# A change to a kernel

A Trainium2 kernel in raw Bass. Each change is traced through the code before it is run; then its result is given, and at the end why.

## The inputs

From the reference program:

~~~python
D_MODEL = 1024
BATCH = 1
SEQ = 128
DEPTH = 2
DEC_BATCH = 1
DEC_SEQ = 512
PAST_LEN = 128
GRID_W = 64
D_SSM = 1024
HEAD_DIM_SSM = 64
N_HEADS_SSM = D_SSM // HEAD_DIM_SSM
N_GROUPS_SSM = 4
D_STATE = 128
D_CONV = 5
SSD_CHUNK = 128
CONV_DIM = D_SSM + 2 * N_GROUPS_SSM * D_STATE
D_GMLP = 1024
N_GROUPS_GMLP = 8
GMLP_GROUP_DIM = D_GMLP // N_GROUPS_GMLP
GMLP_CHUNK = 128
IN_SIZES = (CONV_DIM, D_SSM, 2 * N_HEADS_SSM, D_GMLP, D_GMLP, D_GMLP, D_MODEL, D_MODEL)
D_IN = CONV_DIM + D_SSM + 2 * N_HEADS_SSM + 3 * D_GMLP + 2 * D_MODEL
EPS = 1e-6
kernel_name = 'hybrid_ssd_gmlp_diffusion_step'
_drawn_inputs = setup_inputs
def setup_inputs(seed: int = 0) -> dict:
    key = jax.random.key(seed)
    ks = jax.random.split(key, 24)
    nrm = jax.random.normal
    f32 = jnp.float32
    dt_lo = CONV_DIM + D_SSM
    dt_hi = dt_lo + 2 * N_HEADS_SSM
    w_in = nrm(ks[5], (DEPTH, D_MODEL, D_IN), f32) * D_MODEL ** -0.5
    w_in = w_in.at[:, :, dt_lo:dt_hi].multiply(0.1)
    dt_init = jnp.exp(jax.random.uniform(ks[8], (DEPTH, 2, N_HEADS_SSM), f32,
                                         np.log(1e-3), np.log(1e-1)))
    dt_bias = dt_init + jnp.log(-jnp.expm1(-dt_init))
    return {
        'x_prompt': nrm(ks[0], (BATCH, SEQ, D_MODEL), f32),
        'x_sample': nrm(ks[1], (DEC_BATCH, DEC_SEQ, D_MODEL), f32),
        'state_ssm': 0.5 * nrm(ks[2], (DEC_BATCH, DEPTH, 2, N_HEADS_SSM, HEAD_DIM_SSM, D_STATE), f32),
        'c': nrm(ks[3], (DEC_BATCH, D_MODEL), f32),
        'c_ctx': nrm(ks[4], (D_MODEL,), f32),
        'w_ada': nrm(ks[6], (DEPTH, D_MODEL, 3 * D_MODEL), f32) * 0.5 * D_MODEL ** -0.5,
        'b_ada': 0.01 * nrm(ks[7], (DEPTH, 3 * D_MODEL), f32),
        'norm_w': 1.0 + 0.1 * nrm(ks[9], (DEPTH, D_MODEL), f32),
        'w_in': w_in,
        'conv_w': nrm(ks[10], (DEPTH, D_CONV, CONV_DIM), f32) * D_CONV ** -0.5,
        'conv_b': 0.01 * nrm(ks[11], (DEPTH, CONV_DIM), f32),
        'dt_bias': dt_bias,
        'a_log': jnp.log(jax.random.uniform(ks[12], (DEPTH, 2, N_HEADS_SSM), f32, 1.0, 16.0)),
        'd_skip': 1.0 + 0.1 * nrm(ks[13], (DEPTH, N_HEADS_SSM), f32),
        'ssm_norm_w': 1.0 + 0.1 * nrm(ks[14], (DEPTH, D_SSM), f32),
        'w_out_m': nrm(ks[15], (DEPTH, D_SSM, D_MODEL), f32) * D_SSM ** -0.5,
        'sgu_ln_w': 1.0 + 0.1 * nrm(ks[16], (DEPTH, D_GMLP), f32),
        'sgu_ln_b': 0.1 * nrm(ks[17], (DEPTH, D_GMLP), f32),
        'w_sp': nrm(ks[18], (DEPTH, N_GROUPS_GMLP, GMLP_CHUNK, GMLP_CHUNK), f32) * GMLP_CHUNK ** -0.5,
        'b_sp': 1.0 + 0.1 * nrm(ks[19], (DEPTH, N_GROUPS_GMLP, GMLP_CHUNK), f32),
        'w_out_g': nrm(ks[20], (DEPTH, D_GMLP, D_MODEL), f32) * D_GMLP ** -0.5,
        'w_out': nrm(ks[21], (DEPTH, D_MODEL, D_MODEL), f32) * D_MODEL ** -0.5,
        'final_norm_w': 1.0 + 0.1 * nrm(ks[22], (D_MODEL,), f32),
    }
def setup_inputs(seed=0):
    import zlib
    import numpy as np
    out = dict(_drawn_inputs(seed))
    spreads = {}
    factors = {'conv_b': 2.886,
     'd_skip': 12.576,
     'sgu_ln_w': 5.518,
     'sgu_ln_b': 4.897,
     'b_sp': 5.325,
     'ssm_norm_w': 2.768}
    for name, (base, spread) in spreads.items():
        noise = np.random.default_rng([zlib.crc32(name.encode()), seed]).standard_normal(out[name].shape)
        drawn = base * np.exp(spread * noise) if base else spread * noise
        out[name] = __import__('jax').numpy.asarray(drawn.astype(out[name].dtype))
    for name, factor in factors.items():
        out[name] = (out[name] * factor).astype(out[name].dtype)
    return out
~~~

## The kernel

This version passes the check below. Parts that the changes do not touch are left out, as marked.

~~~python
from contextlib import ExitStack
import concourse.bass as bass
from concourse import mybir
P = 128
DEPTH, DM = 2, 1024
KC = DM // P
CTX, LAT = 128, 512
TOK = CTX + LAT
HALF = TOK // 2
GW, GH = 64, LAT // 64
NCH = TOK // P
NH, HD, NG = 16, 64, 4
HPG = NH // NG
GC = HPG * HD
TAPS = 5
PAD = TAPS // 2
CW = CTX + PAD + LAT
LAT0 = CTX + PAD
RAW = CW + 2 * PAD
PITCH = (RAW + 7) // 8 * 8
NCONV = 16
EPS = 1e-6
N_TILES = 1 + NCONV + 8 + 16 + 8 + 32 + 8
DT_AT = 1
# ... lines 25 to 27 left out
T_UZ, T_G, T_ZM, T_M, T_OUT = 25, 41, 57, 65, 81
# ... lines 29 to 50 left out
A_UNITS = [(c, g) for g in range(NG) for c in range(NCH)]
B_UNITS = [(c, g) for c in range(NCH) for g in range(NG)]
NU = len(A_UNITS)
# ... lines 54 to 60 left out
STANDS = sorted([(at, "a", n) for n, at in enumerate(A_AT)] + [(at, "x", n) for n, at in enumerate(X_AT)]
                + [(at, "v", n) for n, at in enumerate(VT_AT)] + [(PBB_AT, "pbb", 0)]
                + [(at, "sp", n) for n, at in enumerate(SP_AT)] + [(at, "b", n) for n, at in enumerate(B_AT)])
TPS = [(what, n) for at, what, n in STANDS if what in ("x", "v")]
def stands(p):
    return [(at[1], what, n) for at, what, n in STANDS if at[0] == p]
def tp_no(what, n):
    return TPS.index((what, n)) + 1
# ... lines 69 to 75 stand in the diff
def ada_step(L, p):
    return ADA_BASE[L] + ADA_AT[L].index(p + 1) if p + 1 in ADA_AT[L] else None
def order_act():
    out = [(8 * (T_UZ + n + 1), "uz", n) for n in range(16)] + [(8 * (T_G + 2 * j + 1), "glg", j) for j in range(8)]
    out += [(8 * p + k + 0.5, what, n) for (p, k), what, n in STANDS if p > T_UZ and what in ("a", "b")]
    out += [(8 * 28 + 4, "root", 0)] + [(8 * p + k + 5, "yghi", j) for j, (p, k) in enumerate(SP_AT)]
# ... lines 82 to 93 left out
class Chain:
    def __init__(self, eng, sem):
        self.eng, self.sem, self.n = eng, sem, 0
    def mark(self, ins):
        ins.then_inc(self.sem, 1)
        self.n += 1
        return self.n
    def wait(self, n=None):
        self.eng.wait_ge(self.sem, self.n if n is None else n)
    def link(self, ins):
        self.mark(ins)
        self.wait()
def build(nc, xT, wts, wada, cT, bada, normw, finalw, ssmw, convw, dtb, alog, dskip, lnw, lnb,
# ... lines 107 to 112 stand in the diff
        pos[0] += (nbytes + 31) // 32 * 32
        assert pos[0] <= nc.sbuf_usable_end, pos[0]
        return at
    def place(name, shape, at, dt=F32):
        return nc.alloc_sbuf_tensor_at(name, shape, dt, offset=at)
# ... lines 118 to 122 left out
    ACTB = KC * TOK * 4
# ... lines 124 to 129 left out
    w_lo = new("w_lo", [P, 2, KC * P], F32R)
    r_v = region(ACTB)
# ... lines 132 to 137 stand in the diff
    uz = place("uz", [P, KC, TOK], r_uz)
    yg_lo = place("yg_lo", [P, KC, TOK], r_uz, F32R)
    mga = place("mga", [P, KC, TOK], r_uz)
    r_r = region(ACTB)
    mh_hi = place("mh_hi", [P, KC, TOK], r_r, F32R)
    r_x = region(ACTB)
    x_tok = place("x_tok", [P, NCH, DM], r_x)
# ... lines 145 to 149 left out
    r_t = region(ACTB)
    ym_hi = place("ym_hi", [P, KC, TOK], r_t, F32R)
    raw = place("raw", [P, 2, PITCH], r_t)
    cv = place("cv", [P, 2, PITCH], r_t + 8 * PITCH)
    cvt = place("cvt", [P, PITCH], r_t + 16 * PITCH)
    xo = place("xo", [P, 2, PITCH], r_t + 20 * PITCH)
    scp = place("scp", [P, KC, 32], r_t + 20 * PITCH)
    dmat = place("dmat", [P, 2, HPG, P], r_t)
# ... lines 158 to 164 stand in the diff
    ctx_st = place("ctx_st", [P, 2 * GC], r_t + 18432)
    r_wp = region(8 * DM)
    ada_st = place("ada_st", [P, 2, 2, 512], r_wp)
    ada_pre = place("ada_pre", [P, 4 * NF - 1, 2, 512], r_v)
    r_c = region(5 * TOK * 4)
    c_buf = [place(f"c_buf{i}", [P, TOK], r_c + i * TOK * 4) for i in range(5)]
    xw = place("xw", [P, 2, 2, HPG, HD], r_c + 2 * TOK * 4)
    bt = place("bt", [P, 2, P], r_c + 2 * TOK * 4 + 4096)
    dtx = place("dtx", [P, 4, NCH, 32], r_uz)
    cum_bc = [place(f"cum_bc{i}", [P, 2, HPG, P], at) for i, at in enumerate((r_t + 4096, r_c + 2 * TOK * 4))]
    r_a0, r_a1 = region(4096), region(4096)
    ada_row = place("ada_row", [P, 2, 512], r_a1)
    ada_acc = [place(f"ada_acc{i}", [P, 2, 512], at) for i, at in enumerate((r_a0, r_a1))]
# ... lines 178 to 188 stand in the diff
    ident = new("ident", [P, P])
    ones = new("ones", [P, P])
# ... lines 191 to 203 left out
    dskip_sb = new("dskip_sb", [P, DEPTH, NH])
# ... lines 205 to 212 left out
    lnb_sb = new("lnb_sb", [P, KC])
# ... lines 214 to 216 left out
    X = [ctx.enter_context(nc.psum_tensor(f"X{i}", [P, 512], F32)) for i in range(4)]
    def sem(name):
        return ctx.enter_context(nc.semaphore(name))
    w_landed = [sem("w_landed0"), sem("w_landed1")]
    w_split, tile_done, w_go = sem("w_split"), sem("tile_done"), sem("w_go")
# ... lines 222 to 239 left out
    cumT_mm, cum_ready, ex_arg, ex_ready = sem("cumT_mm"), sem("cum_ready"), sem("ex_arg"), sem("ex_ready")
    pads_ready, cv_ready, cvt_ready, conv_done = sem("pads_ready"), sem("cv_ready"), sem("cvt_ready"), sem("conv_done")
    tp_ready, tp_out, ln_ready = sem("tp_ready"), sem("tp_out"), sem("ln_ready")
    bt_mm, bt_ready, xw_ready, s_mm, s_out = sem("bt_mm"), sem("bt_ready"), sem("xw_ready"), sem("s_mm"), sem("s_out")
# ... lines 244 to 254 stand in the diff
    part_ready, part_out, sum_ready = sem("part_ready"), sem("part_out"), sem("sum_ready")
# ... lines 256 to 261 stand in the diff
    def ada_first(n):
        return ada_pre[:, n, :, :] if n < 4 * NF - 1 else ada_st[:, 0, :, :]
# ... lines 264 to 271 left out
    def xcols(pair, c):
        return pair[1][:, 0:P] if c == 0 else pair[0][:, P * (c - 1):P * c]
# ... lines 274 to 281 left out
    def _(sp):
        def weight(t, slot):
            src = wts[t // N_TILES * N_TILES + weight_at(t % N_TILES), :, :]
            sp.dma_start(w_st[:, slot, :], src).then_inc(w_landed[slot], 16)
        def ada(n):
            if n >= 2:
                sp.wait_ge(ada_used, n - 1)
            L, q, hf = JOBS_LATER[n // 4]
            sp.dma_start(ada_st[:, n % 2, :, :], wada[L, q, hf, n % 4, :, :, :]).then_inc(ada_in[n % 2], 16)
        def load_consts():
            for dst, src in ((convw_sb, convw), (dtb_sb, dtb), (ea, alog), (finalw_sb, finalw), (ssmw_sb, ssmw),
                             (dskip_sb, dskip), (lnw_sb, lnw)):
                dst = dst[0:32] if dst is dtb_sb else dst[:]
                sp.dma_start(dst, src).then_inc(consts_in, 16)
        sp.dma_start(c_sb[:, :, :], cT).then_inc(c_in, 16)
        sp.dma_start(xr[:, 0:KC // 2, :], xT[:, 0:KC // 2, :]).then_inc(x_half, 16)
        sp.dma_start(xr[:, KC // 2:KC, :], xT[:, KC // 2:KC, :]).then_inc(x_in, 16)
        sp.dma_start(bada_sb[:, :, :], bada).then_inc(norm_in, 16)
        sp.dma_start(normw_sb[:, :, :], normw).then_inc(norm_in, 16)
        for n in range(4 * NF):
            L, q, hf = JOBS_FIRST[n // 4]
            sp.dma_start(ada_first(n), wada[L, q, hf, n % 4, :, :, :]).then_inc(pre_in[n // 2], 16)
# ... lines 304 to 306 left out
        for t in range(2, DEPTH * N_TILES):
            L, p = divmod(t, N_TILES)
            sp.wait_ge(w_split, WQ * (t - 1))
            weight(t, t % 2)
            j = (p - T_G - 5) // 2
# ... lines 312 to 317 stand in the diff
                    sp.wait_ge(half, 16 * KC // 2 * (L + 1))
                sp.dma_start(mga[:, :, :], mga_dram).then_inc(mga_in, 16)
# ... lines 320 to 326 stand in the diff
            sp.dma_start(yT[:, k, :], xr[:, k, :]).then_inc(out_done, 16)
        sp.wait_ge(out_done, 16 * KC)
        sp.wait_ge(st_stored, 32 * NG * DEPTH)
        sp.wait_ge(x_stored, 16)
    @block.gpsimd
    def _(pool):
        own = Chain(pool, s_pool)
# ... lines 334 to 347 left out
        def split(slot, landed, done):
            pool.wait_ge(w_landed[slot], landed)
            if done is not None:
                pool.wait_ge(tile_done, done)
# ... lines 352 to 355 left out
        def split_lo(slot, q, n):
            cols = quarter(slot, q)
            pool.wait_ge(s_pool, n)
            nc.gpsimd.tensor_tensor(w_lo[:, slot, cols], w_st[:, slot, cols], f(w_hi[:, slot, cols]),
                                    ALU.subtract).then_inc(w_split, 1)
# ... lines 361 to 377 left out
    def _(pe):
        mm = nc.tensor.matmul
        def tile(t, hi, lo, ready=None, hooks=(), more=0):
            if t >= 2:
                pe.wait_ge(acc_free[t % 2], t // 2)
            for k in range(KC):
                last = chunk(t, k, hi, lo, ready, more)
                if k == KC - 1:
                    last.then_inc(tile_done, 1)
# ... lines 387 to 411 left out
        def dt_tile(t, hi, lo, more=0):
            pe.wait_ge(dtw_ready, t // N_TILES + 1)
# ... lines 414 to 448 left out
        def first_mm(n):
            pe.wait_ge(sc_ready, 1)
            at = 4 * n
# ... lines 452 to 488 left out
        def last_tile(t, hi, lo):
            pe.wait_ge(acc_free[t % 2], t // 2)
            a, s = acc_of(t), t % 2
            for part, (c0, c1) in enumerate(LAST):
                rows = slice(P * c0, P * c1)
# ... lines 494 to 506 left out
                last.then_inc((last_half, tile_done)[part], 1)
# ... lines 508 to 543 left out
        def dt_cums2(L):
            pe.wait_ge(tm_ready, L + 1)
            mm(X[3][:, 0:80], tri[:, 0, :], tm[:, :, 32:48], start=True, stop=True)
            mm(X[3][:, 80:160], tri[:, 1, :], tm[:, :, 48:64], start=True, stop=True)
            mm(X[3][:, 160:320], ones[:, :], tm[:, :, 32:64], start=True, stop=True)
            for d in range(2):
# ... lines 550 to 555 stand in the diff
                c, g = A_UNITS[a - 1]
                n = NU * L + a
                pe.wait_ge(bt_ready, n)
# ... lines 559 to 565 left out
            if a < NU:
# ... lines 567 to 570 left out
                nc.tensor.transpose(X[2][:, 0:P], bc[:, g, off:off + P], ident[:, :]).then_inc(bt_mm, 1)
        def b_burst(L, b):
            base = NU * L
            if b >= 2:
# ... lines 575 to 577 left out
                pe.wait_ge(m_ready, base + u + 1)
                if u > 0:
                    pe.wait_ge(y_out, base + u)
                if u == HPG:
                    pe.wait_ge(scan_done, L + 1)
# ... lines 583 to 597 stand in the diff
                c, g = B_UNITS[b]
                off = chunk_off(c)
                if b == 0:
                    pe.wait_ge(s_out, NU * (L + 1))
# ... lines 602 to 612 left out
        def spatial(L, g):
            if g == 0:
                pe.wait_ge(ln_ready, NCH * (L + 1))
                pe.wait_ge(pbb_ready, L + 1)
            else:
                pe.wait_ge(sp_used, 8 * L + g)
            for c in range(NCH):
# ... lines 620 to 633 stand in the diff
        first_mm(0)
        stat_mm(0)
# ... lines 636 to 641 left out
        for L in range(DEPTH):
# ... lines 643 to 666 left out
            for p in range(1 if L > 0 else DT_AT + 1, T_G):
# ... lines 668 to 671 left out
                rows, more = ((p_hi, p_lo), 2) if raw_rows else (h, 0)
# ... lines 673 to 679 left out
            for j in range(8):
                p = T_G + 2 * j
                tile(T0 + p, *h, hooks=within(p))
                tile(T0 + p + 1, yg_hi, yg_lo, ready=(yghi_ready, yg_ready, L) if j == 0 else None,
# ... lines 684 to 690 stand in the diff
                if j == 0:
                    stat_mm(2 * L + 1)
                if p in JOB_AT[L]:
                    job_mm(JOB_AT[L][p])
                tile(T0 + p + 1, ym_hi, ym_lo, ready=(ymhi_ready, ym_ready, L) if j == 0 else None,
# ... lines 696 to 705 left out
    def _(act):
        own = Chain(act, s_act)
        A = nc.scalar.activation
        def free(t, ins):
            ins.then_inc(acc_free[t % 2], 1)
        def pieces(a, dst_ctx, dst_lat, L, parts=P):
            n0 = (HALF - CTX) // GW
            if L % 2 == 0:
                lat = dst_lat.rearrange("p (r w) -> p r w", w=GW)
            else:
                lat = dst_lat.rearrange("p (w r) -> p r w", r=GH)
# ... lines 717 to 719 left out
        def root(n):
            if n % 2 == 1 or n == 0:
                act.wait_ge(stat_ready, n + 1)
                A(rst[:, 0, :], X[0][:, 0:NCH], ACT.Sqrt, scale=1.0 / DM, bias=eps_sb[:, 0:1]).then_inc(root_ready, 1)
# ... lines 724 to 726 left out
        def part_copy(n):
            act.wait_ge(part_ready, n // 2)
            A(rst[:, 0, :], X[0][:, 0:NCH], ACT.Copy).then_inc(part_out, 1)
        def rs_copy(n):
            act.wait_ge(rbc_ready, n + 1)
            A(c_buf[4][:, CTX:TOK], X[0][:, :], ACT.Copy)
            A(c_buf[4][:, 0:CTX], X[1][:, 0:P], ACT.Copy).then_inc(rs_ready, 1)
        def warm_root():
            own.link(A(warm[:, :], eps_sb[:, :], ACT.Sqrt))
        def square(n, k, src):
# ... lines 737 to 740 left out
            A(c_buf[2 + k % 2][:, :], src, ACT.Square).then_inc(sq_ready, 1)
# ... lines 742 to 761 left out
        for L in range(DEPTH):
# ... lines 763 to 768 left out
            def dt_exp():
                act.wait_ge(dte_arg, L + 1)
                A(dtx[:, 0, :, :], dtx[:, 0, :, :], ACT.Exp, scale=-1.0).then_inc(dte_ready, 1)
# ... lines 772 to 783 left out
            if L == 0:
# ... lines 785 to 794 left out
                A(ea[:, :], ea[:, :], ACT.Exp).then_inc(ea_ready, 1)
# ... lines 796 to 813 left out
            def a_copies(a):
                if a > 0:
# ... lines 816 to 819 left out
                    if c == 0:
                        if g > 0 or L > 0:
                            act.wait_ge(st_stored, 32 * (NG * L + g))
# ... lines 823 to 838 left out
                    A(bt[:, a % 2, :], X[2][:, 0:P], ACT.Copy).then_inc(bt_ready, 1)
            def x_copy(j):
# ... lines 841 to 846 stand in the diff
                n = NCONV * L + i
                act.wait_ge(cv_ready, n + 1)
# ... lines 849 to 859 left out
            for p in range(T_UZ):
                t = T0 + p
                if L == 0 or p >= RAWT:
                    act.wait_ge(tile_done, t + 1)
# ... lines 864 to 910 left out
                if i == (4, 5)[L]:
                    act.wait_ge(cum_ready, L + 1)
                    for d in range(2):
                        act.dma_start(cum_dram[L, NH * d:NH * (d + 1), :], cum_t[32 * d:32 * d + NH, :])\
# ... lines 915 to 920 stand in the diff
                    act.dma_start(states[0][:, :], h0[L, 0, :, :]).then_inc(st_in, 16)
                    act.dma_start(states[2 * (NCH - 2) + 1][:, :], h0[L, 1, :, :]).then_inc(st_in, 16)
# ... lines 923 to 930 left out
            def load_cum(b):
                c, g = B_UNITS[b]
                for d in range(2):
                    h = NH * d + HPG * g
# ... lines 935 to 940 stand in the diff
                elif what == "root":
                    act.wait_ge(vvar, L + 1)
                    A(rv[:, :, :], mv[:, :, 1:2], ACT.Sqrt, bias=eps_sb[:, 0:1]).then_inc(vroot, 1)
                elif what == "yghi":
                    act.wait_ge(ya_ready, 8 * L + n + 1)
                    A(yg_hi[:, n, :], c_buf[4][:, :], ACT.Copy).then_inc(yghi_ready, 1)
                elif what == "uz":
                    t = T0 + T_UZ + n
                    act.wait_ge(tile_done, t + 1)
                    if n % 2 == 0:
                        free(t, A(halves(uz[:, n // 2, :]), acc_of(t)[:, :, 0:HALF], ACT.Gelu_apprx_tanh))
                    else:
                        if n > 1:
                            evacuated(act, t - 2)
# ... lines 955 to 960 stand in the diff
                elif what == "glg":
                    t = T0 + T_G + 2 * n
                    act.wait_ge(tile_done, t + 1)
                    evacuated(act, t - 1)
                    free(t, A(halves(c_buf[0]), acc_of(t)[:, :, 0:HALF], ACT.Tanh, scale=0.5))
                else:
                    if 1 <= n <= NU:
                        act.wait_ge(d_ready, NU * L + n)
                        d = dmat[:, (n - 1) % 2, :, :]
                        A(d, d, ACT.Exp).then_inc(e_ready, 1)
                        if n + 1 < NU:
                            load_cum(n + 1)
                    if n < NU:
                        c, g = B_UNITS[n]
                        act.wait_ge(cum_in[n % 2], 32 * (NU // 2 * L + n // 2 + 1))
                        if n >= 2:
                            act.wait_ge(m_ready, NU * L + n - 1)
# ... lines 978 to 984 left out
                        act.wait_ge(gm_ready, NU * L + n + 1)
                        if n < 2:
                            act.wait_ge(sp_used, 8 * L + 4 * (n + 1))
                        for h in range(HPG):
# ... lines 989 to 994 stand in the diff
                evacuated(act, t - 1)
                A(halves(c_buf[0]), acc_of(t)[:, :, 0:HALF], ACT.Tanh, scale=0.5).then_inc(zt_ready, 1)
                act.wait_ge(y2_ready, 8 * L + j + 1)
                square(2 * L + 1, j, c_buf[1][:, :])
                A(ym_hi[:, j, :], c_buf[1][:, :], ACT.Copy, scale=ssmw_sb[:, L, j:j + 1]).then_inc(ymhi_ready, 1)
# ... lines 1000 to 1003 left out
            for j in range(8):
                t = T0 + T_M + 2 * j
                act.wait_ge(tile_done, t + 1)
                if j == 1:
                    act.wait_ge(ym_ready, 8 * (L + 1))
                evacuated(act, t - 1 if j == 0 else t - 2)
                free(t, A(halves(c_buf[j % 2]), acc_of(t)[:, :, 0:HALF], ACT.Tanh, scale=0.5))
                if j == 0:
# ... lines 1012 to 1014 left out
                    A(c_buf[2][:, 0:CTX], X[1][:, 0:P], ACT.Copy, scale=0.5).then_inc(ry_ready, 1)
# ... lines 1016 to 1019 left out
            for j in range(8):
                if L == DEPTH - 1 and j == 7:
                    part_copy(2 * DEPTH)
                    for part, (c0, c1) in enumerate(LAST):
                        rows = slice(P * c0, P * c1)
# ... lines 1025 to 1027 left out
                        A(c_buf[3][:, rows], xr[:, j, rows], ACT.Square).then_inc(sq_ready, 1)
# ... lines 1029 to 1048 left out
    def _(dve):
        own = Chain(dve, s_dve)
        TT, STT, TS = nc.vector.tensor_tensor, nc.vector.scalar_tensor_tensor, nc.vector.tensor_scalar
        def free(t, ins):
            ins.then_inc(acc_free[t % 2], 1)
        def per_head(ap, w):
            return ap.unsqueeze(2).broadcast_to([P, ap.shape[1], w])
        def ada(n):
            job, part = n // 4, n % 4
            src = ada_st[:, n % 2, :, :]
# ... lines 1059 to 1063 left out
            for kk in range(2):
# ... lines 1065 to 1073 left out
                if kk == 0:
                    own.wait()
# ... lines 1076 to 1095 left out
        def add_square(n, k):
            dve.wait_ge(sq_ready, 8 * n + k + 1)
            src = c_buf[2 + k % 2][:, :]
# ... lines 1099 to 1113 left out
        own.link(STT(out=sc[:, 1, :, :], in0=sc[:, 0, :, :], scalar=1.0, in1=c_sb[:, :, :], op0=ALU.add, op1=ALU.mult))
# ... lines 1115 to 1121 left out
        for L in range(DEPTH):
# ... lines 1123 to 1138 left out
            def unscaled(i):
                t, rows = T0 + i, 64 if i == DT_AT else P
                dve.wait_ge(tile_done, t + 1)
# ... lines 1142 to 1166 left out
            else:
                dve.wait_ge(stat_ready, 2 * L + 1)
                dve.wait_ge(part_out, L)
                TT(rst[:, 0, :], rst[:, 0, :], X[0][:, 8:8 + NCH], ALU.add).then_inc(sum_ready, 1)
# ... lines 1171 to 1187 left out
            def dt_abs():
                dve.wait_ge(tmT_ready, L + 1)
                own.link(nc.vector.tensor_copy(dtv, X[2][:, 0:32 * NCH].rearrange("p (c h) -> p c h", h=32)))
                STT(out=e, in0=dtv, scalar=-1.0, in1=dtv, op0=ALU.mult, op1=ALU.max).then_inc(dte_arg, 1)
            def dt_plus():
                dve.wait_ge(dte_ready, L + 1)
                TS(u, e, 1.0, None, ALU.add).then_inc(dtu_ready, 1)
# ... lines 1195 to 1205 left out
            def decay_args():
                dve.wait_ge(cum_mm, L + 1)
                cf = X[3][:, 0:80].rearrange("p (c h) -> p c h", h=NH)
                eb = X[3][:, 80:160].rearrange("p (c h) -> p c h", h=NH)
                tot = X[3][:, 160:320].rearrange("p (c d h) -> p d c h", d=2, h=NH)
# ... lines 1211 to 1224 stand in the diff
            def state_weights():
                dve.wait_ge(ex_ready, L + 1)
                for d in range(2):
                    last = TT(ex[:, d, :, :], ex[:, d, :, :], tm[:, :, NH * d:NH * (d + 1)], ALU.mult)
                own.link(last)
            def a_unit(a):
# ... lines 1231 to 1235 left out
                xg = x_tok[:, c, g * GC:(g + 1) * GC].rearrange("p (h w) -> p h w", w=HD)
# ... lines 1237 to 1244 left out
            for i in range(NCONV):
# ... lines 1246 to 1264 left out
                    dst = bc[:, i, :]
                else:
# ... lines 1267 to 1272 stand in the diff
                    dt_abs()
                    if L == 0:
                        dve.wait_ge(ea_mm, 1)
                        own.link(nc.vector.tensor_copy(ea_bc[:, :, :],
# ... lines 1277 to 1288 left out
            def scan(n):
                i, d = divmod(n, 2)
                if n == 0:
                    dve.wait_ge(st_in, 32 * (L + 1))
                    dve.wait_ge(s_out, NU * (L + 1))
                if n >= 2:
                    own.wait()
                c = 1 + i if d == 0 else NCH - 1 - i
                frm = states[2 * (c - 1) + d]
# ... lines 1298 to 1304 stand in the diff
                else:
                    own.link(ins)
# ... lines 1307 to 1313 stand in the diff
                    in0=X[0][:, :].rearrange("p (c n) -> p c n", n=P), scalar=lnw_sb[:, L, j:j + 1],
                    in1=pbb[:, j, :].unsqueeze(1).broadcast_to([P, NCH - 1, P]), op0=ALU.mult, op1=ALU.add)
                STT(out=c_buf[4][:, 0:CTX], in0=X[1][:, 0:P], scalar=lnw_sb[:, L, j:j + 1], in1=pbb[:, j, :],
                    op0=ALU.mult, op1=ALU.add).then_inc(sp_used, 1)
                dve.wait_ge(sp_used, n + 1)
                own.wait()
                STT(out=c_buf[4][:, :], in0=c_buf[4][:, :], scalar=0.5, in1=uz[:, j, :],
                    op0=ALU.mult, op1=ALU.mult).then_inc(ya_ready, 1)
            def b_unit(b):
                if 1 <= b <= NU:
                    s = (b - 1) % 2
                    c, g = B_UNITS[b - 1]
                    dve.wait_ge(gb_ready, NU * L + b)
# ... lines 1327 to 1331 left out
                    dve.wait_ge(e_ready, NU * L + b)
                    if b >= 3:
                        dve.wait_ge(fbg_ready, (NU + 2) * L + b)
                    TT(mmat[:, s, :, :], dmat[:, s, :, :], gdt[:, s, :, :], ALU.mult).then_inc(m_ready, 1)
                dve.wait_ge(fbg_ready, (NU + 2) * L + b + 1)
                if b < NU:
                    s = b % 2
                    if b >= 2:
                        dve.wait_ge(m_ready, NU * L + b - 1)
# ... lines 1341 to 1372 stand in the diff
                elif what == "bn":
                    if n == 0:
# ... lines 1375 to 1378 left out
                elif what == "var":
                    own.wait()
# ... lines 1381 to 1408 left out
                elif what == "yglo":
                    dve.wait_ge(yghi_ready, 8 * L + n + 1)
                    TT(yg_lo[:, n, :], c_buf[4][:, :], f(yg_hi[:, n, :]), ALU.subtract).then_inc(yg_ready, 1)
                elif what == "og":
                    t = T0 + T_G + 2 * n + 1
                    evacuated(dve, t - 1)
                    dve.wait_ge(tile_done, t + 1)
# ... lines 1416 to 1419 left out
                    free(t, STT(out=halves(c_buf[(1, 4)[n % 2]]), in0=halves(c_buf[0]), scalar=1.0,
                                in1=acc_of(t)[:, :, 0:HALF], op0=ALU.add, op1=ALU.mult))
                else:
                    b_unit(n)
            def later(p):
# ... lines 1425 to 1430 stand in the diff
                dve.wait_ge(zt_ready, 16 * L + 8 + j + 1)
                if j > 0:
                    dve.wait_ge(ymhi_ready, n)
                    dve.wait_ge(ym_ready, n)
                else:
# ... lines 1436 to 1449 stand in the diff
                    op0=ALU.mult, op1=ALU.subtract).then_inc(ym_ready, 1)
                later(T_ZM + j)
            def merge_lo(k):
                dve.wait_ge(mhi_ready, 8 * L + k + 1)
                TT(mh_lo[:, k, :], mg[:, k, :], f(mh_hi[:, k, :]), ALU.subtract).then_inc(mh_ready, 1)
            rstd(2 * L + 1)
            for j in range(8):
# ... lines 1457 to 1463 left out
                dve.wait_ge(tile_done, t + 2)
# ... lines 1465 to 1469 left out
                STT(out=mg[:, j, :], in0=mga[:, j, :], scalar=0.5, in1=mg[:, j, :],
                    op0=ALU.mult, op1=ALU.add).then_inc(mg_ready, 1)
# ... lines 1472 to 1479 left out
            for j in range(8):
# ... lines 1481 to 1483 left out
                dve.wait_ge(tile_done, t + 1)
# ... lines 1485 to 1495 left out
                if L < DEPTH - 1:
# ... lines 1497 to 1501 left out
                    if j == 6:
                        dve.wait_ge(sh_ready, 2 * L + 1)
                        TT(p_lo[:, :, TOK:TOK + 2], mods[:, 3 * (L + 1), :, :].rearrange("p v k -> p k v"),
                           f(p_hi[:, :, TOK:TOK + 2]), ALU.subtract).then_inc(sh_ready, 1)
# ... lines 1506 to 1511 left out
        def last_rstd(part):
            c0, c1 = LAST[part]
            dve.wait_ge(stat_ready, 2 * DEPTH + 1 + part)
            TT(rst[:, 0, c0:c1], rst[:, 0, c0:c1], X[0][:, 8 + c0:8 + c1], ALU.add).then_inc(sum_ready, 1)
            dve.wait_ge(root_ready, 2 * DEPTH + 1 + part)
            nc.vector.reciprocal(rst[:, 1, c0:c1], rst[:, 0, c0:c1]).then_inc(rstd_ready, 1)
        def last_scale(part, k):
            c0, c1 = LAST[part]
            rows = slice(P * c0, P * c1)
# ... lines 1521 to 1524 left out
        last_evac(1, 0, CTX, slice(CTX, 2 * P)).then_inc(last_out, 1)
# ... lines 1526 to 1530 left out
        dve.wait_ge(tile_done, t + 1)
        last_evac(1, 1, 0, slice(2 * P, TOK)).then_inc(last_out, 1)
# ... lines 1533 to 1549 left out
        L, _, n = w.shape
# ... lines 1551 to 1593 left out
~~~

## The check

Each version is built for the chip and then run in the instruction-level simulator with its race detector on. The run must end, and the outputs must be finite and agree with the reference within bounds. A version can fail by a data race, a semaphore race, a deadlock, NaN or inf, wrong values, a read of memory that it has not written, or a refusal by the build. The simulator fills memory that was never written with NaN and refuses most reads of bytes that still belong to an earlier tile.

## Change 1, to the kernel above

~~~diff
--- before.py
+++ after.py
@@ -69,7 +69,7 @@
 JOBS_FIRST = [(0, q, h) for h in (0, 1) for q in (1, 0)]
 NF = len(JOBS_FIRST)
 JOBS_LATER = [(0, 2, 0), (0, 2, 1)] + [(1, q, h) for q in (1, 0, 2) for h in (0, 1)]
-ADA_AT = [[T_ZM + n + 3 for n in range(6)] + [T_M + n + 1 for n in range(14)] + [T_OUT + n + 1 for n in range(4)],
+ADA_AT = [[T_ZM + n + 4 for n in range(5)] + [T_M + n + 1 for n in range(15)] + [T_OUT + n + 1 for n in range(4)],
           [T_M + n + 1 for n in range(8)]]
 ADA_BASE = (0, 24)
 JOB_AT = [{T_M: 1, T_M + 4: 2, T_M + 8: 3, T_M + 12: 4, T_OUT + 1: 5, T_OUT + 5: 6}, {T_M + 6: 7, T_M + 10: 8}]
@@ -107,6 +107,8 @@
           wsp, bsp, h0, yT, st_out, x_mid, cum_dram):
     ctx = ExitStack()
     mga_dram = nc.dram_tensor("mga_dram", (P, KC, TOK), F32, kind="Internal").ap()
+    xf_dram = nc.dram_tensor("xf_dram", (P, KC, TOK), F32, kind="Internal").ap()
+    ex_dram = nc.dram_tensor("ex_dram", (DEPTH, NG, 2, HPG, TOK), F32, kind="Internal").ap()
     pos = [1152]
     def region(nbytes):
         at = pos[0]
@@ -132,6 +134,7 @@
     v_tok = place("v_tok", [P, KC, NCH, P], r_v)
     yg_hi = place("yg_hi", [P, KC, TOK], r_v, F32R)
     mg = place("mg", [P, KC, TOK], r_v)
+    xf = place("xf", [P, KC, TOK], r_v)
     mh_lo = place("mh_lo", [P, KC, TOK], r_v, F32R)
     r_uz = region(KC * (TOK + 2) * 4)
     p_lo = place("p_lo", [P, KC, TOK + 2], r_uz, F32R)
@@ -158,7 +161,7 @@
     mmat = place("mmat", [P, 2, HPG, P], r_t + 8192)
     gdt = place("gdt", [P, 2, HPG, P], r_t + 12288)
     gm = place("gm", [P, 2, 2, P], r_t + 16384)
-    yab = place("yab", [P, 2, HPG, HD], r_t + 18432)
+    yab = place("yab", [P, 2, GC], r_t + 18432)
     scan_tmp = place("scan_tmp", [P, DM], r_t + 4096)
     wsp_sb = place("wsp_sb", [P, 8, P], r_t + 8192)
     pbb = place("pbb", [P, 8, P], r_t + 12288)
@@ -178,11 +181,12 @@
     st_at = [r_r + i * 4096 for i in range(5)] + [r_wp, r_wp + 4096, r_a0]
     states = [place(f"states{i}", [P, DM], at) for i, at in enumerate(st_at)]
     tm = place("tm", [P, NCH, 64], r_a1)
-    ex = place("ex", [P, 6, NCH, NH], r_a1 + 1280)
-    ncf = place("ncf", [P, NCH, NH], r_a1 + 3200)
-    ebs = place("ebs", [P, NCH, NH], r_a1 + 3520)
+    ex = place("ex", [P, 4, NCH, NH], r_a1 + 1280)
+    ncf = place("ncf", [P, NCH, NH], r_a1 + 2560)
+    ebs = place("ebs", [P, NCH, NH], r_a1 + 2880)
     r_cum = region(TOK * 4)
-    cum_t = place("cum_t", [64, TOK], r_cum)
+    cum_t = place("cum_t", [80, TOK], r_cum)
+    ex_bc = [place(f"ex_bc{i}", [P, 2, GC], at) for i, at in enumerate((r_cum, region(2 * GC * 4)))]
     ssq = place("ssq", [P, TOK], r_cum)
     tri = new("tri", [P, 2, P])
     maskb = new("maskb", [P, P])
@@ -244,11 +248,11 @@
     scan_done, vvar, vroot = sem("scan_done"), sem("vvar"), sem("vroot")
     fbg_ready, t_ready, d_ready, e_ready = sem("fbg_ready"), sem("t_ready"), sem("d_ready"), sem("e_ready")
     gm_ready, gb_ready = sem("gm_ready"), sem("gb_ready")
-    m_ready, y_out, y_ready = sem("m_ready"), sem("y_out"), sem("y_ready")
+    m_ready, y_out = sem("m_ready"), sem("y_out")
     zt_ready = sem("zt_ready")
     pbb_mm, pbb_ready, sp_mm, sp_used = sem("pbb_mm"), sem("pbb_ready"), sem("sp_mm"), sem("sp_used")
     ya_ready, yghi_ready, yg_ready = sem("ya_ready"), sem("yghi_ready"), sem("yg_ready")
-    yT_mm, y2_ready, ymhi_ready, ym_ready = sem("yT_mm"), sem("y2_ready"), sem("ymhi_ready"), sem("ym_ready")
+    y2_ready, ymhi_ready, ym_ready = sem("y2_ready"), sem("ymhi_ready"), sem("ym_ready")
     ry_ready, gt_ready, mg_ready, mhi_ready, mh_ready = sem("ry_ready"), sem("gt_ready"), sem("mg_ready"), sem("mhi_ready"), sem("mh_ready")
     amul_ready, rs_ready = sem("amul_ready"), sem("rs_ready")
     phi_ready, plo_ready, sh_ready = sem("phi_ready"), sem("plo_ready"), sem("sh_ready")
@@ -256,6 +260,8 @@
     dtrow_ready, raw_ready = sem("dtrow_ready"), sem("raw_ready")
     sel_ready, vraw_ready, dtw_ready = sem("sel_ready"), sem("vraw_ready"), sem("dtw_ready")
     last_half, last_out = sem("last_half"), sem("last_out")
+    exr_ready, ex_stored, ex_in = sem("exr_ready"), sem("ex_stored"), [sem("ex_in0"), sem("ex_in1")]
+    xf_stored, xf_in = sem("xf_stored"), sem("xf_in")
     fin_ready, mga_in = sem("fin_ready"), sem("mga_in")
     mga_out = [sem("mga_out0"), sem("mga_out1")]
     s_act, s_dve, s_pool = sem("s_act"), sem("s_dve"), sem("s_pool")
@@ -312,6 +318,11 @@
             if 0 <= j < KC and p == T_G + 2 * j + 5:
                 evacuated(sp, L * N_TILES + T_G + 2 * j + 1)
                 sp.dma_start(mga_dram[:, j, :], c_buf[(1, 4)[j % 2]][:, :]).then_inc(mga_out[j % 2], 16)
+            if p == T_ZM + 1:
+                sp.wait_ge(tile_done, L * N_TILES + T_ZM)
+                sp.wait_ge(xf_stored, 32 * KC * (L + 1))
+                for k in (slice(0, KC // 2), slice(KC // 2, KC)):
+                    sp.dma_start(xf[:, k, :], xf_dram[:, k, :]).then_inc(xf_in, 16)
             if p == T_ZM + 5:
                 sp.wait_ge(tile_done, L * N_TILES + T_ZM)
                 for half in mga_out:
@@ -320,7 +331,7 @@
             for i in range(len(ADA_AT[L])):
                 if p == (ADA_AT[L][i - 2] + 3 if i >= 2 else T_ZM + 3):
                     if i == 0:
-                        sp.wait_ge(y_ready, NU * (L + 1))
+                        sp.wait_ge(y_out, NU * (L + 1))
                     ada(ADA_BASE[L] + i)
         for k in range(KC):
             sp.wait_ge(fin_ready, k + 1)
@@ -550,6 +561,9 @@
                 for c in range(NCH):
                     last = mm(xcols((X[2], X[3][:, 320:320 + P]), c)[32 * d:32 * d + NH, :],
                               tm[:, c, 32 + NH * d:32 + NH * (d + 1)], tri[:, d, :], start=True, stop=True)
+            for c in range(NCH):
+                last = mm(xcols((X[2], X[3][:, 320:320 + P]), c)[64:64 + NH, :],
+                          tm[:, c, 32 + NH:32 + 2 * NH], maskb[:, :], start=True, stop=True)
             last.then_inc(cum_mm, 1)
         def a_burst(L, a):
             if a > 0:
@@ -583,15 +597,17 @@
                     pe.wait_ge(sp_used, 8 * (L + 1))
                 off = chunk_off(c)
                 for h in range(HPG):
-                    y = X[3][:, h * HD:(h + 1) * HD]
-                    last = mm(y, mmat[:, s, h, :], x_tok[:, c, g * GC + h * HD:g * GC + (h + 1) * HD],
+                    i, e = divmod(h, 2)
+                    last = mm(X[3][HD * e:HD * (e + 1), P * i:P * (i + 1)],
+                              x_tok[:, c, g * GC + h * HD:g * GC + (h + 1) * HD], mmat[:, s, h, :],
                               start=True, stop=True)
                 if c > 0:
                     cg = bc[:, 4 + g, off:off + P]
-                    cols = slice(g * GC, (g + 1) * GC)
                     for d in range(2):
-                        last = mm(X[u % 2][:, d * GC:(d + 1) * GC], cg, states[2 * (c - 1) + d][:, cols],
-                                  start=True, stop=True)
+                        for i in range(2):
+                            cols = slice(g * GC + P * i, g * GC + P * (i + 1))
+                            last = mm(X[u % 2][:, d * GC + P * i:d * GC + P * (i + 1)],
+                                      states[2 * (c - 1) + d][:, cols], cg, start=True, stop=True)
                 if b >= NU:
                     last.then_inc(fbg_ready, 1)
             if b < NU:
@@ -620,14 +636,6 @@
                 last = mm(xcols((X[0], X[1]), c), v_tok[:, g, c, :], wsp_sb[:, g, :],
                           start=True, stop=True)
             last.then_inc(sp_mm, 1)
-        def y_transposes(L, j):
-            if j == 0:
-                pe.wait_ge(y_ready, NU * (L + 1))
-            else:
-                pe.wait_ge(y2_ready, 8 * L + j)
-            for c in range(NCH):
-                last = nc.tensor.transpose(xcols((X[0], X[1]), c), x_tok[:, c, P * j:P * (j + 1)], ident[:, :])
-            last.then_inc(yT_mm, 1)
         pe.wait_ge(consts_made, 1)
         pe.wait_ge(sel_ready, 1)
         keep_pace(12)
@@ -684,7 +692,6 @@
                      hooks=within(p + 1))
             for j in range(8):
                 tile(T0 + T_ZM + j, *h, hooks=within(T_ZM + j))
-                y_transposes(L, j)
             for j in range(8):
                 p = T_M + 2 * j
                 tile(T0 + p, *h)
@@ -841,6 +848,8 @@
                 if L > 0 and j == 0:
                     act.wait_ge(x_stored, 16)
                 tp_copy(x_tok[:, :, P * j:P * (j + 1)], 16 * L + tp_no("x", j))
+                act.dma_start(xf_dram[:, j, 0:CTX], xo[:, j % 2, 0:CTX]).then_inc(xf_stored, 16)
+                act.dma_start(xf_dram[:, j, CTX:TOK], xo[:, j % 2, LAT0:LAT0 + LAT]).then_inc(xf_stored, 16)
             def v_copy(j):
                 tp_copy(v_tok[:, j, :, :], 16 * L + tp_no("v", j))
             def conv_tanh(i):
@@ -915,6 +924,11 @@
                             .then_inc(cum_stored, 16)
                     act.wait_ge(ex_arg, L + 1)
                     A(ex[:, :, :, :], ex[:, :, :, :], ACT.Exp).then_inc(ex_ready, 1)
+                    for rows in (slice(0, NH), slice(64, 64 + NH)):
+                        A(c_buf[4][rows, :], cum_t[rows, :], ACT.Exp).then_inc(exr_ready, 1)
+                    act.wait_ge(exr_ready, 2 * (L + 1))
+                    for d in range(2):
+                        act.dma_start(ex_dram[L, :, d, :, :], c_buf[4][64 * d:64 * d + NH, :]).then_inc(ex_stored, 16)
                 if i == 9:
                     act.dma_start(lnb_sb[:, :], lnb[L:L + 1, :].rearrange("l (k p) -> p (l k)", p=P),
                                   allow_slow_non_contiguous=True).then_inc(wsp_in, 16)
@@ -935,6 +949,12 @@
                     act.dma_start(cum_bc[b % 2][:, d, :, :],
                                   cum_dram[L, h:h + HPG, P * c:P * (c + 1)].partition_broadcast(P))\
                         .then_inc(cum_in[b % 2], 16)
+            def load_ex(u):
+                c, g = B_UNITS[u]
+                rows = ex_dram[L, g, :, :, P * c:P * (c + 1)].rearrange("d (i e) t -> e (d i) t", e=2)
+                for e in range(2):
+                    act.dma_start(ex_bc[u % 2][HD * e:HD * (e + 1), :, :].rearrange("p d (i t) -> p (d i) t", t=P),
+                                  rows[e].partition_broadcast(HD)).then_inc(ex_in[u % 2], 16)
             for what, n in order_act():
                 if what == "a":
                     a_copies(n)
@@ -955,6 +975,7 @@
                         A(halves(c_buf[0]), acc_of(t)[:, :, 0:HALF], ACT.Tanh, scale=0.5).then_inc(zt_ready, 1)
                     if n == 12:
                         act.wait_ge(cum_stored, 32 * (L + 1))
+                        act.wait_ge(ex_stored, 32 * (L + 1))
                         act.wait_ge(scan_done, L + 1)
                         load_cum(0)
                         load_cum(1)
@@ -989,6 +1010,9 @@
                             j = NH + HPG * g + h
                             last = A(gdt[:, n % 2, h, :], gm[:, n % 2, 1, :], ACT.Copy, scale=tm[:, c, j:j + 1])
                         last.then_inc(gb_ready, 1)
+                        if c > 0:
+                            act.wait_ge(y_out, NU * L + n - 1)
+                            load_ex(n)
             for j in range(8):
                 t = T0 + T_ZM + j
                 act.wait_ge(tile_done, t + 1)
@@ -1211,14 +1235,12 @@
                 TS(ncf[:, :, :], cf, -1.0, None, ALU.mult)
                 nc.vector.tensor_copy(ebs[:, :, :], eb)
                 nc.vector.tensor_copy(ex[:, 1, :, :], eb)
-                nc.vector.tensor_copy(ex[:, 2, :, :], cf)
-                nc.vector.tensor_copy(ex[:, 4, :, :], tot[:, 0])
-                own.link(nc.vector.tensor_copy(ex[:, 5, :, :], tot[:, 1]))
-                TT(ex[:, 0, :, :], ex[:, 4, :, :], ncf[:, :, :], ALU.add)
-                TT(ex[:, 3, :, :], ex[:, 5, :, :], ebs[:, :, :], ALU.subtract).then_inc(ex_arg, 1)
+                nc.vector.tensor_copy(ex[:, 2, :, :], tot[:, 0])
+                own.link(nc.vector.tensor_copy(ex[:, 3, :, :], tot[:, 1]))
+                TT(ex[:, 0, :, :], ex[:, 2, :, :], ncf[:, :, :], ALU.add).then_inc(ex_arg, 1)
             def cum_rows():
-                for d, sign in ((0, 1.0), (1, -1.0)):
-                    rows = slice(32 * d, 32 * d + NH)
+                for at, sign in ((0, 1.0), (32, -1.0), (64, 1.0)):
+                    rows = slice(at, at + NH)
                     TS(cum_t[rows, P:TOK], X[2][rows, :], sign, None, ALU.mult)
                     last = TS(cum_t[rows, 0:P], X[3][rows, 320:320 + P], sign, None, ALU.mult)
                 last.then_inc(cum_ready, 1)
@@ -1267,6 +1289,7 @@
                     dst = xo[:, i % 2, 0:CW]
                     if i >= 10:
                         dve.wait_ge(tp_ready, 16 * L + tp_no("x", i - 10))
+                        dve.wait_ge(xf_stored, 32 * (KC * L + i - 9))
                 STT(out=dst, in0=cvt[:, 0:CW], scalar=1.0, in1=cv[:, i % 2, 0:CW],
                     op0=ALU.add, op1=ALU.mult).then_inc(conv_done, 1)
                 if i == 0:
@@ -1298,7 +1321,7 @@
                 to = states[2 * c] if d == 0 else states[2 * (c - 2) + 1]
                 own.link(TT(scan_tmp[:, :].rearrange("p (h w) -> p h w", w=HD),
                             frm[:, :].rearrange("p (h w) -> p h w", w=HD),
-                            per_head(ex[:, 4 + d, c, :], HD), ALU.mult))
+                            per_head(ex[:, 2 + d, c, :], HD), ALU.mult))
                 ins = TT(to[:, :], to[:, :], scan_tmp[:, :], ALU.add)
                 if n == 5:
                     ins.then_inc(scan_done, 1)
@@ -1307,7 +1330,9 @@
             def sgu(j):
                 n = 8 * L + j
                 dve.wait_ge(sp_mm, n + 1)
-                if j > 0:
+                if j == 0:
+                    dve.wait_ge(ex_stored, 32 * (L + 1))
+                else:
                     dve.wait_ge(yghi_ready, n)
                     dve.wait_ge(yg_ready, n)
                 STT(out=c_buf[4][:, CTX:TOK].rearrange("p (c n) -> p c n", n=P),
@@ -1341,32 +1366,25 @@
                     TT(gm[:, s, 0, :], X[2][:, 0:P], tri[:, 0, :], ALU.mult)
                     TT(gm[:, s, 1, :], X[2][:, 0:P], maskb[:, :], ALU.mult).then_inc(gm_ready, 1)
                 if b >= 2:
-                    c, g = B_UNITS[b - 2]
-                    xf = x_tok[:, c, g * GC:(g + 1) * GC]
-                    xg = xf.rearrange("p (h w) -> p h w", w=HD)
-                    hs = slice(HPG * g, HPG * (g + 1))
-                    yb = yab[:, 1, :, :]
-                    flat = [yab[:, i, :, :].rearrange("p h w -> p (h w)") for i in range(2)]
-                    if b > 2:
-                        dve.wait_ge(y_ready, NU * L + b - 2)
+                    u = b - 2
+                    c, g = B_UNITS[u]
+                    yf = x_tok[:, c, g * GC:(g + 1) * GC]
                     if c > 0:
-                        own.link(TT(yab[:, :, :, :], X[b % 2][:, :].rearrange("p (d h w) -> p d h w", d=2, w=HD),
-                                    ex[:, 2:4, c, hs].unsqueeze(3).broadcast_to([P, 2, HPG, HD]), ALU.mult))
-                        own.link(TT(flat[0], flat[0], flat[1], ALU.add))
-                        own.mark(TT(yb, xg, per_head(dskip_sb[:, L, hs], HD), ALU.mult))
-                        TT(flat[0], flat[0], X[3][:, 0:GC], ALU.add).then_inc(y_out, 1)
+                        if u > 0:
+                            dve.wait_ge(y_out, NU * L + u)
+                        dve.wait_ge(ex_in[u % 2], 32 * ((NU - NG) // 2 * L + (u - NG) // 2 + 1))
+                        own.link(TT(yab[:, :, :], X[u % 2][:, :].rearrange("p (d n) -> p d n", d=2), ex_bc[u % 2][:, :, :],
+                                    ALU.mult))
+                        own.link(TT(yab[:, 0, :], yab[:, 0, :], yab[:, 1, :], ALU.add))
+                        TT(yf, yab[:, 0, :], X[3][:, 0:GC], ALU.add).then_inc(y_out, 1)
                     else:
-                        own.link(nc.vector.tensor_copy(flat[0], X[3][:, 0:GC]))
-                        TT(yb, xg, per_head(dskip_sb[:, L, hs], HD), ALU.mult).then_inc(y_out, 1)
+                        nc.vector.tensor_copy(yf, X[3][:, 0:GC]).then_inc(y_out, 1)
                 if b < NU:
                     c, g = B_UNITS[b]
                     s = b % 2
                     dve.wait_ge(t_ready, NU * L + b + 1)
                     last = TT(dmat[:, s, :, :], cum_bc[s][:, 1, :, :], dmat[:, s, :, :], ALU.min)
                     last.then_inc(d_ready, 1)
-                if b >= 2:
-                    dve.wait_ge(y_out, NU * L + b - 1)
-                    TT(xf, flat[0], flat[1], ALU.add).then_inc(y_ready, 1)
             for what, n in order_dve():
                 if what == "a":
                     a_unit(n)
@@ -1425,6 +1443,12 @@
                 n = ada_step(L, p)
                 if n is not None:
                     ada(4 + n)
+            dcol = lnb_sb
+            for e in range(2):
+                last = nc.vector.tensor_copy(dcol[HD * e:HD * (e + 1), :],
+                                             dskip_sb[HD * e:HD * (e + 1), L, :].rearrange("p (k e) -> p e k", e=2)[:, e, :])
+            own.link(last)
+            dve.wait_ge(y_out, NU * (L + 1))
             for j in range(8):
                 t = T0 + T_ZM + j
                 n = 8 * L + j
@@ -1436,14 +1460,20 @@
                     dve.wait_ge(mga_out[0], 16 * KC // 2 * (L + 1))
                 free(t, STT(out=halves(c_buf[1]), in0=halves(c_buf[0]), scalar=1.0,
                             in1=acc_of(t)[:, :, 0:HALF], op0=ALU.add, op1=ALU.mult))
+                y = xf[:, j, :]
+                dve.wait_ge(xf_in, 16 * (2 * L + j // 4 + 1))
+                own.link(STT(out=y.rearrange("p (c n) -> p c n", n=P), in0=y.rearrange("p (c n) -> p c n", n=P),
+                             scalar=dcol[:, j:j + 1], in1=x_tok[:, :, P * j:P * (j + 1)], op0=ALU.mult, op1=ALU.add))
                 evacuated(dve, t)
-                dve.wait_ge(yT_mm, n + 1)
-                cx = c_buf[1][:, 0:CTX]
-                STT(out=cx, in0=X[1][:, 0:P], scalar=0.5, in1=cx, op0=ALU.mult, op1=ALU.mult)
-                lat = c_buf[1][:, CTX:TOK].rearrange("p (r w) -> p r w", w=GW)
-                src = X[0][:, :].rearrange("p (r w) -> p r w", w=GW) if L % 2 == 0 else \
-                    X[0][:, :].rearrange("p (w r) -> p r w", r=GH)
-                STT(out=lat, in0=src, scalar=0.5, in1=lat, op0=ALU.mult, op1=ALU.mult).then_inc(y2_ready, 1)
+                if L % 2 == 0:
+                    z = c_buf[1][:, :]
+                    STT(out=z, in0=y, scalar=0.5, in1=z, op0=ALU.mult, op1=ALU.mult).then_inc(y2_ready, 1)
+                else:
+                    z = c_buf[1][:, 0:CTX]
+                    STT(out=z, in0=y[:, 0:CTX], scalar=0.5, in1=z, op0=ALU.mult, op1=ALU.mult)
+                    z = c_buf[1][:, CTX:TOK].rearrange("p (r w) -> p r w", w=GW)
+                    STT(out=z, in0=y[:, CTX:TOK].rearrange("p (w r) -> p r w", r=GH), scalar=0.5, in1=z,
+                        op0=ALU.mult, op1=ALU.mult).then_inc(y2_ready, 1)
                 add_square(2 * L + 1, j)
                 dve.wait_ge(ymhi_ready, n + 1)
                 STT(out=ym_lo[:, j, :], in0=c_buf[1][:, :], scalar=ssmw_sb[:, L, j:j + 1], in1=f(ym_hi[:, j, :]),
~~~

### Trace

**Step 1, the hunks in order.**
- `ADA_AT[0]`: ada steps move; 5+15+4 is still 24.
- `xf_dram`, `ex_dram`: new DRAM tensors.
- `xf` is placed at `r_v`. `yab` becomes `[P, 2, GC]`.
- `ex` shrinks from 6 to 4 planes; `ncf` and `ebs` move. `cum_t` has 80 rows. `ex_bc` uses `r_cum` plus a new 2048-byte region.
- Semaphores: `y_ready` and `yT_mm` go; `exr_ready`, `ex_stored`, `ex_in`, `xf_stored`, `xf_in` arrive.
- SP: reload of `xf`; ada waits on `y_out`.
- PE: a third row set in the cumulative sums, y computed transposed, `y_transposes` removed.
- ACT: `x_copy` stores `xo` to DRAM; exp rows go through `c_buf[4]`; `load_ex`.
- DVE: `ex` planes, `cum_rows`, a conv wait, the `scan` index, an `sgu` wait, `b_unit`, `dcol`, and a z stage reading `xf` and `x_tok`.

**Step 2, `r_a1` sizes.** `tm` takes 5·64·4 = 1280 bytes and `ex` 4·5·16·4 = 1280, ending at 2560. `ncf` ends at 2880 and `ebs` at 3200, below 4096. `ex_bc[0]` is 2048 bytes inside the 2560 of `r_cum`. Growth is 2048 bytes; the total cannot be formed from the printed lines.

**Step 3, meaning of the `ex` planes.** Plane 0 is total minus `cf`, plane 1 is `eb`, planes 2 and 3 are the totals. `state_weights` uses planes 0 and 1; `scan` uses `ex[:, 2 + d]`. The copies precede `own.link`, and `ex_arg` rides on the last TT. These agree.

**Step 4, cumulative rows.** The new matmuls write partitions 64 to 79 of X[2] and X[3], with M = 16, a legal column start. The old backward factor was exp(total − `ebs`), which needs a mask of s ≥ t including the diagonal. `gm[:, s, 1, :]` uses `maskb` as the backward mask. Its construction is left out, so no fault is shown.

**Step 5, transposed y.** For h = 3, i = 1 and e = 1: the output is X[3][64:128, 128:256], the stationary operand x is [s, 64], and the moving `mmat` is [s, t]. That gives [channel, t]. The state part uses 128 state columns as stationary and `cg` as moving, giving the same layout. `yf` columns g·256 + 128·i are block j = 2g + i, which the z stage reads as `x_tok[:, :, P * j:P * (j + 1)]`. PE's reads of that x block precede `fbg_ready`, which DVE waits for at `(NU + 2) * L + b + 1`. Values and order hold.

**Step 6, `ex_bc` slots.** Units 4 to 19 load two DMAs each. For u = 4 the wait is 32·1, for u = 6 it is 32·2, for u = 18 it is 32·8; L = 1 starts from base 8. Reuse at n waits for `y_out` NU·L + n − 1, which covers unit n − 2, the last user of the slot. DVE makes that increment in `b_unit(n)` after `gm_ready`, so ACT and DVE do not block each other. `cum_t` is free because `cum_stored` and `exr_ready` were waited for.

**Step 7, `c_buf[4]` staging.** ACT writes rows 0–15 and 64–79, waits `exr_ready` 2(L+1), then stores. `sgu(0)` waits `ex_stored` before its write. Earlier DVE readers of the rs broadcast are partly left out. The store pairs a `[4, 4, 640]` destination with a `[16, 640]` source: 10240 elements each. The Trainium skill does not say whether differing shapes are refused.

**Step 8, `xf` over `r_v`.** The reload waits `tile_done` L·N_TILES + T_ZM, so the tiles reading `yg_hi` are done, and `xf_stored` 32·KC·(L+1), all sixteen stores per layer. Later `mg` writes follow DVE's waits on both halves. Memory order closes here.

**Step 9, the count on `xf_in`.** SP issues two DMAs back to back on one semaphore. For j = 0 in L = 0 DVE waits for 16 of a possible 32. The Trainium skill's DMA page says two in-flight DMAs sharing a semaphore can fill each other's count. So 16 does not prove that the first half landed. This is a real suspicion of a semaphore race, met at T_ZM.

**Step 10, the count on `xf_stored`.** At i = 10 DVE waits for 32, meant as `x_copy(0)`. If ACT can issue `x_copy(1)` before that wait is met, its increments can help. Conv 9 finished earlier on DVE, so nothing printed forbids it, but the `X_AT` positions are left out. At i = 15 the wait is 32·6, covering j = 5.

**Step 11, who waits for stores 6 and 7?** `x_copy(6)` reads `xo[:, 0, :]` and `x_copy(7)` reads `xo[:, 1, :]` by DMA. The only waits on `xf_stored` are the conv waits, at most 32·(8L+6) in the layer, and SP's at T_ZM + 1. The semaphore is new, so no omitted unchanged line can name it.
PITCH is 648, so `xo` occupies r_t + 12960 to 18144. `gdt` is r_t + 12288 to 16384, `gm` 16384 to 18432, `pbb` 12288 to 16384. All are written in the b and spatial phases, before T_ZM. Before the change only PE read `xo`, and the transposes' semaphores released it. Now ACT writes `A(gdt[:, n % 2, h, :], ...)` and DVE writes `gm` with no wait on the stores' completion.
Could a later ACT-queue load, waited through `cum_in`, order them? The same page says completion is not FIFO per issuing engine, so it cannot.
The stores and these overlay writes are unordered on every schedule: a write after read hazard on SBUF.

**Step 12, `dcol` and the rest.** `dcol` overwrites `lnb_sb` after the spatial work that used it; partition starts 0 and 64 are legal. The L = 1 branch permutes y columns as the old code did. Replacing `y_ready` by `y_out` keeps count NU(L+1). None of this adds a fault.

**Step 13, weighing.** The most certain fault on printed lines is the unordered reuse of `xo`'s bytes after stores 6 and 7. It is met before T_ZM, so before the `xf_in` count. The conv count of step 10 might be reported earlier as a semaphore race, but rests on unseen positions. The forecast is a data race in the `r_t` overlay, with a semaphore race as runner-up.

Verdict before the run: it fails with a data race (chance of passing: 24 in 100).

### Result

The version failed with a semaphore race.

~~~text
SemaphoreRace: DVE (I-13995) waits for semaphore $220 xf_stored >= 32, which can be met by Activation (I-11771) (incremented it to 16), Activation (I-11772) (incremented it to 32) and also by Activation (I-11792) (incremented it to 48), Activation (I-11793) (incremented it to 64): on hardware the wait may pass after either.
~~~

## Trying a fix

Step 10 found it: I-11771/I-11772 are likely `x_copy(0)`'s stores, I-11792/I-11793 `x_copy(1)`'s, and DVE waits for 32. Stores need one semaphore per `xo` slot. Step 9's `xf_in` count has the same slip; step 11's reuse needs stores 6 and 7 waited for.

~~~diff
--- before.py
+++ after.py
@@ -262,5 +262,6 @@
     last_half, last_out = sem("last_half"), sem("last_out")
     exr_ready, ex_stored, ex_in = sem("exr_ready"), sem("ex_stored"), [sem("ex_in0"), sem("ex_in1")]
-    xf_stored, xf_in = sem("xf_stored"), sem("xf_in")
+    xf_stored = [sem("xf_stored0"), sem("xf_stored1")]
+    xf_in = [sem("xf_in0"), sem("xf_in1")]
     fin_ready, mga_in = sem("fin_ready"), sem("mga_in")
     mga_out = [sem("mga_out0"), sem("mga_out1")]
@@ -321,7 +322,8 @@
             if p == T_ZM + 1:
                 sp.wait_ge(tile_done, L * N_TILES + T_ZM)
-                sp.wait_ge(xf_stored, 32 * KC * (L + 1))
-                for k in (slice(0, KC // 2), slice(KC // 2, KC)):
-                    sp.dma_start(xf[:, k, :], xf_dram[:, k, :]).then_inc(xf_in, 16)
+                for stored in xf_stored:
+                    sp.wait_ge(stored, 16 * KC * (L + 1))
+                for k, landed in zip((slice(0, KC // 2), slice(KC // 2, KC)), xf_in):
+                    sp.dma_start(xf[:, k, :], xf_dram[:, k, :]).then_inc(landed, 16)
             if p == T_ZM + 5:
                 sp.wait_ge(tile_done, L * N_TILES + T_ZM)
@@ -848,7 +850,11 @@
                 if L > 0 and j == 0:
                     act.wait_ge(x_stored, 16)
+                stored = xf_stored[j % 2]
+                act.wait_ge(tp_ready, 16 * L + tp_no("x", j))
+                act.dma_start(xf_dram[:, j, 0:CTX], xo[:, j % 2, 0:CTX]).then_inc(stored, 16)
+                act.dma_start(xf_dram[:, j, CTX:TOK], xo[:, j % 2, LAT0:LAT0 + LAT]).then_inc(stored, 16)
+                if j >= KC - 2:
+                    act.wait_ge(stored, 16 * KC * (L + 1))
                 tp_copy(x_tok[:, :, P * j:P * (j + 1)], 16 * L + tp_no("x", j))
-                act.dma_start(xf_dram[:, j, 0:CTX], xo[:, j % 2, 0:CTX]).then_inc(xf_stored, 16)
-                act.dma_start(xf_dram[:, j, CTX:TOK], xo[:, j % 2, LAT0:LAT0 + LAT]).then_inc(xf_stored, 16)
             def v_copy(j):
                 tp_copy(v_tok[:, j, :, :], 16 * L + tp_no("v", j))
@@ -1290,5 +1296,5 @@
                     if i >= 10:
                         dve.wait_ge(tp_ready, 16 * L + tp_no("x", i - 10))
-                        dve.wait_ge(xf_stored, 32 * (KC * L + i - 9))
+                        dve.wait_ge(xf_stored[i % 2], 32 * (KC // 2 * L + (i - 10) // 2 + 1))
                 STT(out=dst, in0=cvt[:, 0:CW], scalar=1.0, in1=cv[:, i % 2, 0:CW],
                     op0=ALU.add, op1=ALU.mult).then_inc(conv_done, 1)
@@ -1462,5 +1468,5 @@
                             in1=acc_of(t)[:, :, 0:HALF], op0=ALU.add, op1=ALU.mult))
                 y = xf[:, j, :]
-                dve.wait_ge(xf_in, 16 * (2 * L + j // 4 + 1))
+                dve.wait_ge(xf_in[j // (KC // 2)], 16 * (L + 1))
                 own.link(STT(out=y.rearrange("p (c n) -> p c n", n=P), in0=y.rearrange("p (c n) -> p c n", n=P),
                              scalar=dcol[:, j:j + 1], in1=x_tok[:, :, P * j:P * (j + 1)], op0=ALU.mult, op1=ALU.add))
~~~

On either slot's semaphore the next stores follow the conv that waits, so every count names its own DMAs; `xf_in` gets one semaphore per half. Stores 6 and 7 now land before their `tp_copy`, so ACT's later writes and DVE's `gm`, behind the A units, follow them. The risk is the left-out writer of `pbb`, which must follow those copies, and left-out readers of `c_buf[4]`. Two more semaphores should fit. Chance of passing: 74 in 100.

The patched version passed the check.

The run bears out one semaphore per `xo` slot (the patched version was not run on a chip). No run tested the split of `xf_in`, the early stores or the wait at `j >= KC - 2` alone. For `gdt`, "step 11's reuse needs stores 6 and 7 waited for" is not borne out: `load_cum` and `cum_in` likely order it already. For `gm` and `pbb`, left-out lines decide.

## Why change 1 failed

The Trainium skill's DMA page gives the rule: DMAs in flight on one semaphore can fill each other's count. Before the change only PE read `xo`, and `tp_ready` released a slot.

On a chip, fast engines' increments from `x_copy(1)` could stand in for a lagging engine of `x_copy(0)`, and DVE would overwrite `xo[:, 0, :]` while it is still being read.

The trace in hindsight. Step 10 saw the wait, and step 13 ranked it lower because it rests "on unseen positions". Two pairs of stores, one counter and no printed wait between them were enough to rank it first. Step 9 was stronger still: two back-to-back loads and a wait for 16 make a race on printed lines alone, though it is met later.

Step 11's hazard "on every schedule" goes too far, and for `gdt` it misread the page. Completion is not FIFO per issuing engine, but within one ring a later packet's write comes after an earlier packet's read. The stores and the `load_cum` loads leave on ACT's queue with 128 outermost, so likely over the same 16 engines. A full `cum_in` then implies that the stores have read `xo`. For `gm`, no printed line settles the order.

To carry over. When several DMAs are added on one semaphore, check for each intermediate wait whether a later DMA can be in flight before it is met. If so, and nothing orders that DMA after the increments that the wait counts, the count names no DMA. Give each slot its own semaphore, wait for the whole count, or order the later DMA after the wait or after the increments that it counts.
